# A change to a kernel

A Trainium2 kernel in raw Bass. Each change is traced through the code before it is run; then its result is given, and at the end why.

## The inputs

From the reference program:

~~~python
D_MODEL = 1024
BATCH = 1
SEQ = 512
DEPTH = 2
N_A = DEPTH // 2
N_B = DEPTH - N_A
N_VRES = max(N_A - 1, 0)
HEAD_DIM = 64
N_HEADS = D_MODEL // HEAD_DIM
D_FF = 4 * D_MODEL
DECAY_LORA = 64
AAA_LORA = 64
MV_LORA = 32
GATE_LORA = 160
Q_BLOCK = 128
N_MOD = 6
NORM_EPS = 1e-6
GN_EPS = 64e-5
L2_EPS = 1e-12
CTX_LEN = 256
GRID_W = 64
N_MIXERS = 2
EXPAND = 2
D_INNER = EXPAND * D_MODEL
MLSTM_HEADS = 4
MLSTM_HEAD_DIM = D_INNER // MLSTM_HEADS
CHUNK = 64
CONV_K = 3
FOURIER_GROUPS = 8
FOURIER_GROUP_DIM = D_INNER // FOURIER_GROUPS
N_MLSTM_LAYERS = (DEPTH + 1) // 2
N_FOURIER_LAYERS = DEPTH // 2
LAST_MLSTM = ((DEPTH - 1) // N_MIXERS) * N_MIXERS
EPS = 1e-6
H = MLSTM_HEADS
DH = MLSTM_HEAD_DIM
_drawn_inputs = setup_inputs
def setup_inputs(seed=0):
    out = dict(first_inputs(seed))
    for name, value in second_inputs(seed + 1).items():
        if name != "x":
            out[name + "_2"] = value
    return out
def setup_inputs(seed=0):
    import zlib
    import numpy as np
    out = dict(_drawn_inputs(seed))
    spreads = {}
    factors = {'rw_w1': 8.0,
     'rw_w2': 8.0,
     'rw_kk': 3.925,
     'rw_ka': 3.745,
     'rw_lnw': 4.175,
     'rw_lnb': 6.234,
     'kv_norm_g': 8.0,
     'kv_mod_b': 8.0,
     'kv_kg': 8.0,
     'fx_qg': 8.0,
     'm_conv_b_2': 2.97,
     'm_b_i_2': 8.0}
    for name, (base, spread) in spreads.items():
        noise = np.random.default_rng([zlib.crc32(name.encode()), seed]).standard_normal(out[name].shape)
        drawn = base * np.exp(spread * noise) if base else spread * noise
        out[name] = __import__('jax').numpy.asarray(drawn.astype(out[name].dtype))
    for name, factor in factors.items():
        out[name] = (out[name] * factor).astype(out[name].dtype)
    return out
~~~

## The kernel

This version passes the check below. Parts that the changes do not touch are left out, as marked.

~~~python
from contextlib import ExitStack
import numpy as np
import concourse.bass as bass
from concourse import mybir
F32 = mybir.dt.float32
F32R = mybir.dt.float32r
ACT = mybir.ActivationFunctionType
ALU = mybir.AluOpType
AX = mybir.AxisListType
ds = bass.ds
P = 128
T = 512
D = 1024
KT = D // P
TX = 256
TA = TX + T
# ... lines 17 to 19 left out
CH = 64
# ... lines 21 to 46 left out
        up, down = x["mlp_up"][i], x["mlp_down"][i]
# ... lines 48 to 131 left out
    same = i[:, None] // 64 == i[None] // 64
# ... lines 133 to 189 left out
        at = 0
# ... lines 191 to 204 left out
    def up(self, sem):
        self.made[sem] = self.made.get(sem, 0) + 1
        self.latest = sem
        return sem, 1
# ... lines 209 to 218 left out
    def need(self, sem, k=1):
        self.took[sem] = self.took.get(sem, 0) + k
        return sem, self.book.base.get(sem, 0) + self.took[sem]
# ... lines 222 to 255 left out
    def sem(self, name):
        if name not in self.sems:
            self.sems[name] = self.ctx.enter_context(self.nc.semaphore(name))
        return self.sems[name]
# ... lines 260 to 280 left out
def program(nc, A, out, plan, vat, cat):
    ctx = ExitStack()
    with ctx:
        book = Book(nc, ctx)
        PE, AC, VE, GP, SP = book.engines
        sem = book.sem
        signal = book.flag
        def fixed(name, shape, dt=F32):
            return ctx.enter_context(nc.sbuf_tensor(name, shape, dt))
# ... lines 290 to 311 left out
        def tiles(name, at, n=None, dt=F32, shape=None):
            shape = shape or [P, n, T]
            words = int(np.prod(shape[1:]))
            assert at * T + words <= NT * T, (name, at, words, NT)
            if name not in named:
                named[name] = nc.alloc_sbuf_tensor_at(name, shape, dt, offset=off0 + at * 2048)
            return named[name]
        ps = ctx.enter_context(nc.psum_tensor("ps", [P, 8, 512], F32))
# ... lines 320 to 325 left out
        ident, ones, head = C("ident"), C("ones"), C("head")
        raws = [kind for kind, _, n in plan for _ in range(n)]
        source, firsts, at = [], {}, {"split": 0, "made": 0}
# ... lines 329 to 374 left out
        def split_weights(pool, upto):
            upto = min(upto, n_split)
            while sent["pool"] < upto:
                q = r = sent["pool"]
                n = 1 if q < SPL or q - SPL < turn["done"] else upto - q
                def one(k, i):
# ... lines 381 to 386 left out
                    pool.tensor_tensor(wlo[:, s], wraw[:, f], whi[:, s].bitcast(F32),
                                       ALU.subtract).then_inc(w_split, 1)
# ... lines 389 to 405 left out
        def block_of(e, q, i, xhi, xlo, nk, width, tokens=((0, T),), k0=0, first=True, final=True, m0=0, mn=None,
                     open_bank=None, tell=True, bank_free=None, tile_ready=None):
            s = q % SPL
            turn["begun"] = max(turn["begun"], q + 1)
            wh = whi[:, s, :nk * width].rearrange("p (k c) -> p k c", k=nk)
            wl = wlo[:, s, :nk * width].rearrange("p (k c) -> p k c", k=nk)
            e.wait_ge(w_split, q + i + 1)
            told = not tell
            for m in range(width // P if mn is None else mn):
                for a, (t0, nt) in enumerate(tokens):
                    if open_bank is None or first:
                        b = turn["acc"] % turn["banks"]
                        turn["acc"] += 1
                        for w in (bank_free() if bank_free else PE.again(acc_free[b])):
                            e.wait_ge(*w)
                        if open_bank is not None:
                            open_bank[m] = b
                    else:
                        b = open_bank[m]
                    mc = slice((m0 + m) * P, (m0 + m + 1) * P)
                    for k in range(nk):
                        if tile_ready and m == 0 and a == 0:
                            e.wait_ge(*tile_ready(k))
                        passes = ((wh, xhi), (wh, xlo), (wl, xhi))
                        for j, (w, x) in enumerate(passes):
                            o = e.matmul(ps[:, b, :nt], w[:, k, mc], x[:, k0 + k, t0:t0 + nt],
                                         start=first and k == 0 and j == 0,
                                         stop=final and k == nk - 1 and j == 2)
                            if not told:
                                o.then_inc(w_used, 1)
                                told = True
                    if final:
                        o.then_inc(*PE.up(acc_ready))
        def block_by_tile(e, q, xhi, xlo, tile_ready, tokens=((0, T),), bank_free=None):
# ... lines 440 to 451 left out
            for k in range(KT):
                for w in tile_ready(k):
                    e.wait_ge(*w)
                for a, (m, t0, nt, b) in enumerate(accs):
# ... lines 456 to 461 left out
                    if k == KT - 1:
                        o.then_inc(*PE.up(acc_ready))
        def tokens_of(e, q, i, xhi, xlo, nk=8, width=256):
# ... lines 465 to 468 left out
            for t in range(T // P):
# ... lines 470 to 480 left out
                o.then_inc(*PE.up(acc_ready))
# ... lines 482 to 496 left out
        def square(e, k, src, squared, summed, ring=None):
# ... lines 498 to 506 left out
        def root(e, rooted, at=7):
# ... lines 508 to 517 left out
        def norm_of_x(gain, shift, fresh=True):
# ... lines 519 to 531 left out
            def on_dve(e):
# ... lines 533 to 535 left out
                for k in range(KT + 1):
# ... lines 537 to 541 left out
                    if k:
                        e.wait_ge(*rounded.at(k))
                        e.scalar_tensor_tensor(hl[:, k - 1], ps[:, 4 + (k - 1) % 3], shift(k - 1),
                                               hh[:, k - 1].bitcast(F32), ALU.add, ALU.subtract).then_inc(*parted.inc())
# ... lines 546 to 674 left out
        with nc.Block() as block:
# ... lines 676 to 683 left out
            decays, decayed, step = signal("decays_made"), signal("tile_decayed"), signal("own_step")
# ... lines 685 to 757 left out
            def _(dve):
# ... lines 759 to 768 left out
                def mix_low(n):
                    j, k = mixes[n]
                    dve.wait_ge(*mix_high.at(n + 1))
                    dve.tensor_tensor(mix_to[j][1][:, k], ps[:, 5 + n % 2], mix_to[j][0][:, k].bitcast(F32),
                                      ALU.subtract).then_inc(*mix_ready.inc())
# ... lines 774 to 782 left out
                def hidden_low(n, x, lo, hi):
                    dve.wait_ge(*hid_high.at(n + 1))
                    dve.tensor_tensor(lo, x, hi.bitcast(F32), ALU.subtract).then_inc(*hid_ready.inc())
                def stepped(o):
                    o.then_inc(*step.inc())
# ... lines 788 to 791 left out
                def inverse_lengths(j):
# ... lines 793 to 796 left out
                    dve.wait_ge(*step.at(n))
                    dve.reciprocal(part(kk_inv[:, 1]), part(kk_inv[:, 0])).then_inc(*kk_inverted.inc())
                def decay(g):
# ... lines 800 to 818 left out
                    dve.wait_ge(*step.at(n))
                    m = stepped(dve.tensor_tensor(ps[:, 5], ps[:, 5], ax, ALU.mult))
                    dve.wait_ge(*step.at(m))
# ... lines 822 to 857 left out
            def _(act):
# ... lines 859 to 879 left out
                def read_out(dst, func, bias=0.0, rows=slice(0, P)):
                    b = bank()
                    act.wait_ge(*AC.need(acc_ready))
                    act.activation(dst, ps[rows, b], func, bias=bias).then_inc(*AC.up(acc_free[b]))
# ... lines 884 to 963 left out
        d_blk, d_inv, d_turn = (nc.dram_tensor(n, (2, P, 1024), F32, kind="Internal").ap()
# ... lines 965 to 1011 left out
        before = {name: order[i - 7][0] for i, (name, _) in enumerate(order) if i >= 7}
# ... lines 1013 to 1082 left out
        with nc.Block() as block:
# ... lines 1084 to 1113 left out
            def project_tensor(pe):
# ... lines 1115 to 1119 left out
                pe.wait_ge(*PE.need(sem("x_ready"), KT))
# ... lines 1121 to 1142 left out
            def project_vector(dve):
# ... lines 1144 to 1153 left out
                for k in range(KT + 1):
# ... lines 1155 to 1161 left out
                    if k:
                        dve.wait_ge(*VE.need(sem("rounded")))
                        dve.tensor_tensor(hl[:, k - 1], yg[:, (k - 1) % 2], hh[:, k - 1].bitcast(F32),
                                          ALU.subtract).then_inc(*VE.up(sem("x_ready")))
# ... lines 1166 to 1189 left out
            def _(sp):
# ... lines 1191 to 1193 left out
                def blocks_out(hf):
                    sp.wait_ge(*by_dve.at(nth["GB", 4 * hf + 3, 1][1]))
                    src = arena[:, A_t(4 * hf):A_t(4 * hf) + 4].rearrange("p a (i t) -> p (a i) t", t=CH)
                    for q in range(4):
                        dst = d_blk[hf, 32 * q:32 * q + 32].rearrange("i (s t) -> s i t", t=32)
                        sp.dma_start(dst, src[32 * q:32 * q + 32, :, 32 * (q % 2):32 * (q % 2) + 32]).then_inc(*blk_out.dma())
# ... lines 1200 to 1202 left out
                def inverse_back(hf):
# ... lines 1204 to 1209 left out
                    dst = arena[:, A_t(4 * hf):A_t(4 * hf) + 4].rearrange("p a (i t) -> p (a i) t", t=CH)
                    for q in range(4):
                        src = d_inv[hf, 32 * q:32 * q + 32].rearrange("i (s t) -> s i t", t=32)
                        sp.dma_start(dst[32 * q:32 * q + 32, :, 32 * (q % 2):32 * (q % 2) + 32], src).then_inc(*inv_in.dma())
# ... lines 1214 to 1252 left out
            def _(pe):
# ... lines 1254 to 1344 left out
                def corrected(p):
                    begin(("FG", p, 0), ("FG", p, 1), after=(("T12", p // 2),))
                    step = AT_t(p) - AV_t(p)
# ... lines 1348 to 1356 left out
                def transfer(p):
                    begin(("EP", p, 0), ("EP", p, 1), after=(("FG", p, 0), ("FG", p, 1)))
                    step = BT_t(p) - RB_t(p)
# ... lines 1360 to 1476 left out
            def _(act):
# ... lines 1478 to 1480 left out
                def copied(unit, dst):
                    act.activation(dst, source(unit), ACT.Copy).then_inc(*by_act.inc())
# ... lines 1483 to 1552 left out
            def _(dve):
# ... lines 1554 to 1566 left out
                def masked(unit, planes):
                    h = unit[2]
                    src = source(unit).rearrange("p (c a t) -> p c a t", a=2, t=CH)
                    dst = planes.rearrange("p a (c h t) -> p c a h t", h=2, t=CH)[:, :, :, h]
                    mask = C("mrec").rearrange("p (b a t) -> p b a t", b=1, a=2).broadcast_to([P, 4, 2, CH])
                    taken(dve.tensor_tensor(dst, src, mask, ALU.mult))
                def front(p):
                    step = RB_t(p) - A_t(p)
# ... lines 1575 to 1682 left out
        def mlp_phase(layer, gain_no, context=False):
# ... lines 1684 to 1686 left out
            with nc.Block() as block:
# ... lines 1688 to 1841 left out
                def _(dve):
                    def up_tile(n):
# ... lines 1844 to 1846 left out
                        dve.tensor_tensor(midl[n // KT % 2][:, n % KT], rsq[:, n % 4],
                                          midh[n // KT % 2][:, n % KT].bitcast(F32), ALU.subtract).then_inc(*mid_low.inc())
# ... lines 1849 to 1900 left out
        with nc.Block() as block:
# ... lines 1902 to 1941 left out
            def _(dve):
# ... lines 1943 to 1949 left out
                dve.tensor_tensor(f16[:, 2], f16[:, 2], f16[:, 1], ALU.subtract).then_inc(*VE.up(chain))
# ... lines 1951 to 1971 left out
        sums = fixed("sums", [P, 4, 2, 4])
# ... lines 1973 to 1975 left out
        with nc.Block() as block:
# ... lines 1977 to 2005 left out
            def _(pe):
                made = [0]
                def bank_free():
# ... lines 2009 to 2190 left out
            def _(dve):
                def low_of(j):
                    dve.wait_ge(*root_high.at(j + 1))
                    dve.tensor_tensor(rms_split[LOW, j], lengths[j][:], rms_split[:16, j].bitcast(F32), ALU.subtract).then_inc(*rows_made.inc())
# ... lines 2195 to 2223 left out
                def part(i):
                    dve.wait_ge(*rounded.at(i + 1))
                    dve.tensor_tensor(ol[:, i], otile[:], oh[:, i].bitcast(F32), ALU.subtract).then_inc(*parted.inc())
# ... lines 2227 to 2265 left out
        h2h, h2l = (tiles(n, a, dt=F32R, shape=[P, KT, TA]) for n, a in (("h2h", 8), ("h2l", 20)))
        LAT = slice(TX, TA)
# ... lines 2268 to 2284 left out
        spans = ((0, TX), (TX, T))
# ... lines 2286 to 2289 left out
        for h in range(HM):
# ... lines 2291 to 2295 left out
            for i, n in enumerate(score_order(h)):
                order += [("s", h, n)] + [("v", HM - 1, i)] * (h == HM - 2)
        place = {what: j for j, what in enumerate(order)}
        parted_tiles = [what for what in order if what[0] == "q"]
        low_place = {what: j for j, what in enumerate(parted_tiles)}
        read_place = {what: j for j, what in enumerate(
            w for w in order if w not in low_place and w[:2] != ("v", HM - 1))}
        phase_start()
        with nc.Block() as block:
# ... lines 2305 to 2324 left out
            CX = slice(0, TX)
            def h_of(n):
                what, k = h_items[n]
                if what == "ctx":
                    return ctx_sb[:, k], coef[:, 6, k:k + 1], ps[:, 6, :TX], ada0[:, 1, k:k + 1], k, CX, TX
                return x_sb[:, k], lat_gain[:, k:k + 1], ps[:, 7], ada0[:, 0, k:k + 1], k, LAT, T
# ... lines 2331 to 2337 left out
            def _(sp):
                sp.wait_ge(*x_final.at(KT))
                sp.dma_start(d_keep, x_sb[:]).then_inc(*x_kept.dma())
                load_weights(sp, firsts["qk0"][0])
# ... lines 2342 to 2346 left out
            def _(pool):
                def low(h, m):
                    pool.wait_ge(*xc_high(h, m))
                    pool.tensor_tensor(xcl[:, m], xcs[m], xch[:, m].bitcast(F32),
                                       ALU.subtract).then_inc(*GP.up(sem("xc_ready")))
                split_weights(pool, firsts["xm1"][1] + 1)
                low(0, 0)
                low(0, 1)
                split_weights(pool, firsts["xm1"][1] + 2)
                low(0, 2)
                split_weights(pool, firsts["qk0"][1] + 1)
                low(0, 3)
                split_weights(pool, firsts["qk3"][1] + 1)
                split_weights(pool, ahead(*names)[1])
            @block.tensor
            def _(pe):
                made = [0]
                def bank_free():
                    made[0] += 1
                    return [taken(*order[made[0] - 1 - NACC])] if made[0] > NACC else []
                def tile_bank():
                    b = turn["acc"] % turn["banks"]
                    turn["acc"] += 1
                    for w in bank_free():
                        pe.wait_ge(*w)
                    return b
                def turn_values(h, n):
                    b = tile_bank()
                    for m in range(4):
                        o = pe.transpose(ps[:, b, P * m:P * m + P], xms[h % 2][:, m, P * n:P * n + P], ident)
                    o.then_inc(*PE.up(acc_ready))
                def xm_of(h):
                    if h == 0:
                        block_by_tile(pe, firsts["xm0"][1], h2h, h2l, h_ready, tokens=spans, bank_free=bank_free)
                        block_of(pe, firsts["xm0"][1] + 1, 0, h2h, h2l, KT, 256, tokens=spans, bank_free=bank_free)
                        return
                    for m in range(4):
                        block_of(pe, firsts[f"xm{h}"][1] + m // 2, 0, h2h, h2l, KT, 256, tokens=spans, m0=m % 2, mn=1,
                                 tell=m % 2 == 0, bank_free=bank_free)
# ... lines 2386 to 2390 left out
                for to, sp_, of in ((7, spread2, stat2[:, 2]), (6, spread, stat[:, 1])):
# ... lines 2392 to 2394 left out
                    for t in range(4):
                        o = pe.matmul(ps[:, to, P * t:P * t + P], of[:, t:t + 1].broadcast_to([P, P]), ident, start=True, stop=True)
# ... lines 2397 to 2399 left out
                for h in range(HM):
# ... lines 2401 to 2403 left out
                    if h < HM - 1:
                        pe.wait_ge(*PE.need(sem("xc_ready"), 4))
                    qb = firsts[f"qk{h}"][1]
                    qk_hi, qk_lo = (w[:, qb % SPL].rearrange("p (k c) -> p k c", k=4) for w in (whi, wlo))
                    pe.wait_ge(w_split, qb + 1)
                    for m in range(4):
                        b = tile_bank()
                        for k in range(4):
                            if h == HM - 1 and m == 0:
                                pe.wait_ge(*last_low[0].at(k + 1))
                            for j, (w, x) in enumerate(((qk_hi, xch), (qk_hi, xcl), (qk_lo, xch))):
                                o = pe.matmul(ps[:, b], w[:, k, P * m:P * m + P], x[:, k, LAT], start=k == 0 and j == 0,
# ... lines 2416 to 2418 left out
                        o.then_inc(*PE.up(acc_ready))
# ... lines 2420 to 2425 left out
                    for b, (t0, nt_) in zip((4, 5), spans):
                        for j, src in enumerate((xm, xch, xcl)):
# ... lines 2428 to 2434 left out
                    for i, s in enumerate(score_order(h)):
                        b = tile_bank()
                        for m in range(4):
                            for j, (x, q) in enumerate(((xch, qh), (xch, ql), (xcl, qh))):
                                o = pe.matmul(ps[:, b], x[:, m, P * s:P * s + P], q[:, m], start=m == 0 and j == 0,
                                              stop=m == 3 and j == 2)
                        o.then_inc(*PE.up(acc_ready))
# ... lines 2442 to 2444 left out
            def _(act):
                def read_out(dst, n, **kw):
                    b = bank()
                    act.wait_ge(*AC.need(acc_ready))
                    act.activation(dst, ps[:, b, :n], ACT.Copy, **kw).then_inc(*AC.up(acc_taken))
# ... lines 2450 to 2452 left out
                def silu(h, m):
# ... lines 2454 to 2456 left out
                    act.dma_start(d_x[h, :, m], xcs[m][:, LAT]).then_inc(*AC.up16(sem(f"skip_sent{m}")))
                def high_x(m, part=slice(0, TA)):
# ... lines 2459 to 2467 left out
                def high_of(dst):
                    b = bank()
                    act.wait_ge(*AC.need(acc_ready))
                    act.activation(dst, ps[:, b].rearrange("p (k c) -> p k c", c=P), ACT.Copy).then_inc(*high_made.inc())
                def round_h(n):
                    src, gain, norm, shift, k, part, width = h_of(n)
                    act.wait_ge(*scaled.at(n + 1))
                    act.activation(h2h[:, k, part], ps[:, 4 + n % 2, :width], ACT.Identity, bias=shift).then_inc(*rounded.inc())
# ... lines 2476 to 2492 left out
                for h in range(HM):
# ... lines 2494 to 2512 left out
                    for i, s in enumerate(score_order(h)):
                        read_out(ssb[:, s], T, scale=KS)
                        if h == HM - 2:
# ... lines 2516 to 2519 left out
                            if i == 3:
                                for m in range(4):
                                    high_x(m, LAT)
# ... lines 2523 to 2533 left out
            def _(dve):
# ... lines 2535 to 2540 left out
                def part_h(n):
                    src, gain, norm, shift, k, part, width = h_of(n)
                    dve.wait_ge(*rounded.at(n + 1))
                    dve.scalar_tensor_tensor(h2l[:, k, part], ps[:, 4 + n % 2, :width], shift, h2h[:, k, part].bitcast(F32),
                                             ALU.add, ALU.subtract).then_inc(*parted.inc())
# ... lines 2546 to 2572 left out
                conv_acc = ps[:, 6:8].rearrange("p b t -> p (b t)")[:, :TA]
                def conv(h, m, beside=None):
# ... lines 2575 to 2584 left out
                    def add(kh, kw, dst, src):
                        dve.wait_ge(*VE.last())
                        dve.scalar_tensor_tensor(dst, src, w(kh, kw), dst, ALU.mult, ALU.add).then_inc(*VE.up(chain))
                    dve.tensor_scalar(y, z, w(1, 1), None, ALU.mult).then_inc(*VE.up(chain))
                    add(1, 0, y[:, 1:TX], z[:, 0:TX - 1])
                    add(1, 2, y[:, 0:TX - 1], z[:, 1:TX])
                    yr = y[:, LAT].rearrange("p (r c) -> p r c", c=64)
                    zr = z[:, LAT].rearrange("p (r c) -> p r c", c=64)
                    for tap, (kh, kw) in enumerate((a, b) for a in range(3) for b in range(3) if (a, b) != (1, 1)):
# ... lines 2594 to 2612 left out
                def last_lows(j, part):
                    for m in range(4):
                        dve.wait_ge(*xc_high(HM - 1 + j, m))
                        dve.tensor_tensor(xcl[:, m, part], xcs[m][:, part], xch[:, m, part].bitcast(F32),
                                          ALU.subtract).then_inc(*last_low[j].inc())
                def low(h, m):
                    dve.wait_ge(*xc_high(h, m))
                    dve.tensor_tensor(xcl[:, m], xcs[m], xch[:, m].bitcast(F32),
                                      ALU.subtract).then_inc(*VE.up(sem("xc_ready")))
                def low_of(what, h, n):
# ... lines 2623 to 2627 left out
                    dve.tensor_tensor(lo, ps[:, place[what, h, n] % NACC].rearrange("p (k c) -> p k c", c=P), hi.bitcast(F32),
                                      ALU.subtract).then_inc(*low_made.inc())
                for m in range(4):
                    conv(0, m)
                for h in range(HM):
# ... lines 2633 to 2640 left out
                    else:
# ... lines 2642 to 2644 left out
                        last_lows(0, LAT)
                        for n in range(4, 6):
                            value_sum(h, n)
                            value_read(h, n)
                        last_lows(1, CX)
                        for n in range(4):
                            low_of("q", h, n)
                    dve.wait_ge(*gates_made.at(h + 1))
                    dve.tensor_tensor(gacc[:, :TX], gacc[:, :TX], ps[:, 4, :TX], ALU.add).then_inc(*VE.up(chain))
# ... lines 2654 to 2667 stand in the diff
        mb = tiles("mb", 32, 2)
        wt, hsq = tiles("wt", 4, 2), tiles("hsq", 38, 2)
        hb = tiles("hb0", 0, 4), tiles("hb1", 70, 4)
        o_out = tiles("o_out", 0, 4)
        d_o = nc.dram_tensor("d_o", (P, ET, T), F32, kind="Internal").ap()
        y_sb = tiles("y_sb", 32, 16)
        skip_sb = tiles("skip_sb", 48, 16)
# ... lines 2675 to 2682 left out
        def wide_out(e, name, y_low, squared, added, summed):
            def two_tiles(j):
                open_bank = {}
                for k in range(2):
                    if j == 0:
                        e.wait_ge(*y_low.at(KT * (k + 1)))
                    block_of(e, firsts[name][1] + 2 * j + k, 0, yh, yl, KT, 256, k0=KT * k, first=k == 0,
# ... lines 2690 to 2697 left out
        with nc.Block() as block:
# ... lines 2699 to 2707 left out
            def load_y(e, g):
                four = slice(4 * g, 4 * g + 4)
# ... lines 2710 to 2742 left out
            def _(pe):
                def spread(i, n):
                    if i and n == 0:
                        pe.wait_ge(*PE.need(sem("spread_taken"), 2))
                    rr = slice(32 * n, 32 * n + 4)
                    one = ident[rr, 32 * n + i:32 * n + i + 1].broadcast_to([4, P])
                    pe.matmul(ps[:, 6 + n], one, nmax[rr], start=True, stop=True).then_inc(*PE.up(sem("spread")))
                def sums(i, some):
                    for s, d in some:
                        t0, t1 = region(d, s)
                        g = 64 * d + 32 * (s % 2)
                        pe.wait_ge(*PE.need(sem("sw_ready")))
                        o = pe.matmul(ps[g:g + 32, 4, t0:t1], ones[:, :32], sw[d][:, s, t0:t1], start=s < 2, stop=s >= 4)
                    o.then_inc(*PE.up(sem("den")))
                def den_columns():
                    pe.wait_ge(*PE.need(sem("den_rows_out")))
                    for t in range(4):
                        o = pe.matmul(ps[:, 5, 2 * t:2 * t + 2], den_rows[:, P * t:P * t + P], C("half"), start=True, stop=True)
                    o.then_inc(*PE.up(sem("den_turned")))
                def spread_inverse():
                    pe.wait_ge(*PE.need(sem("divisors")))
                    for d in range(2):
                        for t in range(4):
                            o = pe.matmul(ps[:, 5 - d, P * t:P * t + P], den_col[:, 2, t, d:d + 1].broadcast_to([P, P]), ident,
                                          start=True, stop=True)
                    o.then_inc(*PE.up(sem("inverse_spread")))
                def square_sum_of(m, bank_):
                    pe.wait_ge(*PE.need(sem("h_squared")))
# ... lines 2771 to 2773 left out
                    o.then_inc(*PE.up(sem("h_square_used")))
                def spread_dev(bank_):
                    pe.wait_ge(*PE.need(sem("dev_inverse")))
                    for t in range(4):
                        o = pe.matmul(ps[:, bank_, P * t:P * t + P], stat[:, 1, t:t + 1].broadcast_to([P, P]), ident,
                                      start=True, stop=True)
                    o.then_inc(*PE.up(sem("dev_spread")))
                def values(m, first=0, last=6):
                    if first == 0:
                        pe.wait_ge(*PE.need(sem(f"v_in{m}"), 16))
                    for s in range(first, last):
                        if m == 0:
                            pe.wait_ge(*PE.need(sem("p_ready2")))
                        o = pe.matmul(ps[:, m], vld[:, s, P * m:P * m + P], pp[:, s], start=s == 0, stop=s == 5)
                        if m == 3 and s < 5:
                            o.then_inc(*PE.up(sem("p_used")))
                    if last == 6:
                        o.then_inc(*PE.up(sem("h_done")))
                made = [0]
                def o_bank():
                    made[0] += 1
# ... lines 2795 to 2824 stand in the diff
                            square_sum_of(s - 1, 3)
                    if i:
                        spread_dev(3)
                    values(1)
                    values(2)
                    if more:
                        sums(i + 1, parts)
                    if i:
                        pe.wait_ge(*PE.need(sem("h_normed")))
                    values(3, 0, 2)
                    if more:
                        den_columns()
                    values(3, 2, 4)
                    if more:
                        spread_inverse()
# ... lines 2840 to 2843 left out
                    if not more:
                        pe.wait_ge(*PE.need(sem("h_taken"), 4 * HM))
                        block_of(pe, firsts["z"][1], 0, h2h, h2l, KT, 256, tokens=((TX, T),))
                        for m in range(4):
                            square_sum_of(m, 4)
                q = firsts["z"][1] + 1
                block_of(pe, q, 0, h2h, h2l, KT, 256, tokens=((TX, T),), mn=1)
                spread_dev(4)
                block_of(pe, q, 0, h2h, h2l, KT, 256, tokens=((TX, T),), m0=1, mn=1, tell=False)
                linear(pe, "z", h2h, h2l, part=(2, 8), tokens=((TX, T),))
                wide_out(pe, "mo", y_low, squared, added, summed)
            @block.scalar
            def _(act):
# ... lines 2857 to 2859 left out
                def exps(i, a, b):
                    for n in range(a, b):
# ... lines 2862 to 2867 left out
                        if s >= 2:
                            diag = slice(P * (s - 2), P * (s - 1))
# ... lines 2870 to 2873 left out
                        if t1 > t0:
                            o = act.activation(wt[:, n % 2, t0:t1], mb[:, d, t0:t1], ACT.Exp, bias=gcol[:, d, s, i:i + 1])
# ... lines 2876 to 2882 left out
                def magnitudes():
                    act.wait_ge(*AC.need(sem("den_turned")))
                    act.activation(den_col[:, 0].rearrange("p t d -> p (t d)"), ps[:, 5, :8],
                                   ACT.Abs).then_inc(*AC.up(sem("den_abs")))
# ... lines 2887 to 2897 left out
                def keep_o(n):
                    r = n % 4
                    act.wait_ge(*AC.need(acc_ready))
                    if n >= 4:
                        act.wait_ge(*o_kept[r].at(16 * (n // 4)))
                    act.activation(o_out[:, r], ps[:, r], ACT.Sigmoid).then_inc(*o_read.inc())
                    act.wait_ge(*o_read.at(n + 1))
                    act.dma_start(d_o[:, n], o_out[:, r]).then_inc(*o_kept[r].dma())
                act.wait_ge(*AC.need(sem("gz_ready"), 2))
                act.activation(gl[:], gz[:], ACT.Abs).then_inc(*AC.up(sem("gl")))
                act.wait_ge(*AC.last())
# ... lines 2909 to 2929 stand in the diff
                        act.wait_ge(*AC.need(sem("divisors")))
                        spread_taken(0)
                        spread_taken(1)
                        exps(i + 1, 0, 4)
                    result(i, 0)
                    if more:
                        exps(i + 1, 4, 12)
# ... lines 2937 to 2942 left out
                    if more:
                        magnitudes()
# ... lines 2945 to 2978 left out
            def _(dve):
                def step(o, s=None):
                    o.then_inc(*VE.up(s or sem("dve")))
                    dve.wait_ge(*VE.last())
                def weights(i):
                    dve.wait_ge(*VE.need(sem("spread_taken"), 2))
                    dve.wait_ge(*VE.need(sem("s_in"), 16))
                    def log_weight(n):
                        s, d = parts[n]
                        diag = slice(P * (s - 2), P * (s - 1))
                        dve.scalar_tensor_tensor(wt[:, n % 2, diag], mb[:, d, diag], gcol[:, d, s, i:i + 1],
                                                 C(("later", "causal")[d]), ALU.add, ALU.add).then_inc(*VE.up(sem("w_log")))
                    for n, (s, d) in enumerate(parts):
                        t0, t1 = region(d, s)
                        if n + 1 < len(parts) and parts[n + 1][0] >= 2:
                            log_weight(n + 1)
                        dve.wait_ge(*VE.need(sem("w_exp")))
                        step(dve.tensor_tensor(sw[d][:, s, t0:t1], wt[:, n % 2, t0:t1], sld[:, s, t0:t1], ALU.mult),
                             sem("sw_ready"))
                def divisors(i):
# ... lines 2999 to 3005 stand in the diff
                    em = [ps[:, 5 - d] for d in range(2)]
                    for s in range(6):
                        f0, r1 = region(0, s)[0], region(1, s)[1]
                        if last_values:
                            dve.wait_ge(*(VE.need(sem("p_used")) if s < 5 else VE.need(sem("h_done"), 4)))
                        step(dve.tensor_tensor(pp[:, s, f0:], sw[0][:, s, f0:], em[0][:, f0:], ALU.mult))
# ... lines 3012 to 3014 left out
                        step(dve.tensor_tensor(sw[1][:, s, f0:r1], sw[1][:, s, f0:r1], em[1][:, f0:r1], ALU.mult))
# ... lines 3016 to 3025 left out
                def ordered(dst, src, d, parts=((0, TX), (TX, TA))):
                    for a, b in parts:
                        view = src[:, a:b]
                        step(dve.tensor_copy(dst[:, a:b], view[:, ::-1] if d else view))
                for b, (t0, nt_) in zip((6, 7), spans):
                    dve.wait_ge(*gates_summed.at(b - 5))
# ... lines 3032 to 3056 stand in the diff
                    divided(i > 0)
                    if i:
                        normed(i - 1)
                    if i + 1 < HM:
                        weights(i + 1)
                        divisors(i + 1)
                normed(HM - 1)
                for i in range(4):
# ... lines 3065 to 3079 left out
                    for j in range(4):
                        n = 4 * i + j
                        dve.wait_ge(*VE.need(sem("y_high")))
                        dve.tensor_tensor(yl[:, n], ps[:, 4 + j], yh[:, n].bitcast(F32), ALU.subtract).then_inc(*y_low.inc())
# ... lines 3084 to 3092 left out
        with nc.Block() as block:
# ... lines 3094 to 3116 left out
            def _(pe):
                made = [0]
                def bank_free():
                    made[0] += 1
                    return [u_read.at(made[0] - NACC)] if made[0] > NACC else []
                def project(g):
                    if g == 0:
                        block_by_tile(pe, firsts["fu"][1], hh, hl, normed, bank_free=bank_free)
                        return
                    block_of(pe, firsts["fu"][1] + g, 0, hh, hl, KT, 256, bank_free=bank_free)
                def channels(g):
                    pe.wait_ge(*u_read.at(2 * g + 2))
                    for t in range(2):
# ... lines 3130 to 3132 left out
                        for at, to, cols in ((P * t, slice(0, P + 1), slice(0, P + 1)),
                                             (HC + (P - 1) * t, slice(P + 1, HC), slice(P + 1, HC))):
# ... lines 3135 to 3235 left out
            def _(dve):
                def fold(g):
                    for k in range(2):
# ... lines 3239 to 3245 left out
                        dve.tensor_tensor(u[:, HC:], ps[:, b, 1:2 * P], late, ALU.subtract).then_inc(*u_read.inc())
# ... lines 3247 to 3249 left out
                def positions(g):
                    dve.wait_ge(*sin_read.at(g + 1))
                    dve.wait_ge(*cos_done.at(g + 1))
                    for m, op in enumerate((ALU.add, ALU.subtract)):
# ... lines 3254 to 3267 left out
                for i in range(4):
# ... lines 3269 to 3272 left out
                    for j in range(4):
                        n = 4 * i + j
                        dve.wait_ge(*y_high.at(n + 1))
                        dve.tensor_tensor(yl[:, n], ps[:, 4 + j], yh[:, n].bitcast(F32), ALU.subtract).then_inc(*y_low.inc())
# ... lines 3277 to 3314 left out
~~~

## The check

Each version is built for the chip and then run in the instruction-level simulator with its race detector on. The run must end, and the outputs must be finite and agree with the reference within bounds. A version can fail by a data race, a semaphore race, a deadlock, NaN or inf, wrong values, a read of memory that it has not written, or a refusal by the build. The simulator fills memory that was never written with NaN and refuses most reads of bytes that still belong to an earlier tile.

## Change 1, to the kernel above

~~~diff
--- before.py
+++ after.py
@@ -2654,14 +2654,17 @@
                     dve.tensor_tensor(gacc[:, LAT], gacc[:, LAT], ps[:, 5],
                                       ALU.add).then_inc(*VE.up(sem("gates_read")))
         gz, gl = tiles("gz", 55, shape=[P, TA]), tiles("gl", 57, shape=[P, TA])
-        li, lf, bcum, gdir, mrun = (tiles(n, 59 + 3 * j, shape=[4, 2, TA]) for j, n in enumerate(
+        li, lf, bcum, gdir, mrun = (tiles(n, 59 + 3 * j, shape=[36, TA]) for j, n in enumerate(
             ("li", "lf", "bcum", "gdir", "mrun")))
-        one4 = tiles("one4", 38, shape=[4, TA])
-        gnat = tiles("gnat", 32, shape=[4, 2, TA])
-        nmax, nm = tiles("nmax", 35, shape=[36, T]), tiles("nm", 6, shape=[4, 2, T])
+        one36 = tiles("one36", 38, shape=[36, TA])
+        gnat = tiles("gnat", 32, shape=[36, TA])
+        nmax, nm = tiles("nmax", 35, shape=[36, T]), tiles("nm", 6, shape=[36, T])
+        def way(d):
+            return slice(32 * d, 32 * d + 4)
         gate_cols = fixed("gate_cols", [P, 80])
-        gcol = gate_cols[:, :48].rearrange("p (d s h) -> p d s h", d=2, s=6)
-        floor, den_col = fixed("floor", [P, 4, 2, 4]), fixed("den_col", [P, 3, 4, 2])
+        by_way = gate_cols[:].rearrange("p (d c) -> p d c", d=2)
+        gcol = by_way[:, :, :24].rearrange("p d (s h) -> p d s h", s=6)
+        floor, den_col = fixed("floor", [P, 2, 4, 4]), fixed("den_col", [P, 3, 4, 2])
         den_rows = tiles("den_rows", 34, shape=[P, T])
         sld, vld, pp = tiles("sld", 40, 6), tiles("vld", 46, 6), tiles("pp", 64, 6)
         sw = tiles("swf", 52, 6), tiles("swr", 58, 6)
@@ -2795,30 +2798,33 @@
                     return [o_read.at(made[0] - NACC)] if made[0] > NACC else []
                 for b, (t0, nt_) in zip((6, 7), spans):
                     pe.matmul(ps[:, b, :nt_], C("gates"), gacc[:, t0:t0 + nt_], start=True, stop=True).then_inc(*gates_summed.inc())
-                for j in range(8):
+                for j in range(7):
                     block_of(pe, firsts["o"][1] + j, 0, h2h, h2l, KT, 256, tokens=((TX, T),), bank_free=o_bank)
-                    if j == 4:
+                    if j == 3:
                         pe.wait_ge(*PE.need(sem("gate_rows"), 4))
                         for d in range(2):
                             for s in range(6):
-                                o = pe.transpose(ps[:, 5, 24 * d + 4 * s:24 * d + 4 * s + 4], gnat[:, d, P * s:P * s + P],
-                                                 ident[:4, :4])
+                                o = pe.transpose(ps[:, 4 + d, 4 * s:4 * s + 4], gnat[way(d), P * s:P * s + P],
+                                                 ident[way(d), way(d)])
                             for t in range(4):
-                                c = 48 + 8 * t + 4 * d
-                                o = pe.transpose(ps[:, 5, c:c + 4], nm[:, d, P * t:P * t + P], ident[:4, :4])
-                        o.then_inc(*PE.up(sem("g_turned")))
+                                c = 24 + 4 * t
+                                o = pe.transpose(ps[:, 4 + d, c:c + 4], nm[way(d), P * t:P * t + P], ident[way(d), way(d)])
+                            o.then_inc(*PE.up(sem("g_turned")))
                         spread(0, 0)
                         spread(0, 1)
-                    if j == 6:
+                    if j == 5:
                         sums(0, parts)
+                den_columns()
+                block_of(pe, firsts["o"][1] + 7, 0, h2h, h2l, KT, 256, tokens=((TX, T),), mn=1, bank_free=o_bank)
+                spread_inverse()
+                block_of(pe, firsts["o"][1] + 7, 0, h2h, h2l, KT, 256, tokens=((TX, T),), m0=1, mn=1, tell=False,
+                         bank_free=o_bank)
                 for i in range(HM):
                     more = i + 1 < HM
                     if i == 0:
-                        den_columns()
                         spread(1, 0)
                         spread(1, 1)
                         pe.wait_ge(*o_read.at(ET))
-                        spread_inverse()
                     for s in range(6):
                         values(0, s, s + 1)
                         if i and 1 <= s < 5:
@@ -2909,21 +2915,23 @@
                 act.activation(gl[:], gl[:], ACT.Exp, scale=-1.0).then_inc(*AC.up(sem("gl")))
                 act.wait_ge(*AC.last())
                 act.activation(gl[:], gl[:], ACT.Ln, bias=1.0).then_inc(*AC.up(sem("gl")))
-                for n in range(10):
+                for n in range(8):
                     keep_o(n)
                 spread_taken(0)
                 spread_taken(1)
                 act.wait_ge(*AC.need(sem("gcol_ready")))
-                act.activation(floor[:].rearrange("p t d h -> p (t d h)"), gate_cols[:, 48:],
+                act.activation(floor[:].rearrange("p d t h -> p d (t h)"), by_way[:, :, 24:],
                                ACT.Exp).then_inc(*AC.up(sem("floor_ready")))
                 act.wait_ge(sem("spread_taken"), book.base.get(sem("spread_taken"), 0) + 2)
                 exps(0, 0, 12)
-                for n in range(10, 14):
+                for n in range(8, 12):
                     keep_o(n)
                 den_read()
+                for n in range(12, 14):
+                    keep_o(n)
+                magnitudes()
                 for n in range(14, ET):
                     keep_o(n)
-                magnitudes()
                 for i in range(HM):
                     more = i + 1 < HM
                     if more:
@@ -2999,7 +3007,7 @@
                     dve.wait_ge(*VE.need(sem("den_abs")))
                     if i == 0:
                         dve.wait_ge(*VE.need(sem("floor_ready")))
-                    step(dve.tensor_tensor(den_col[:, 1], den_col[:, 0], floor[:, :, :, i], ALU.max))
+                    step(dve.tensor_tensor(den_col[:, 1], den_col[:, 0], floor[:].rearrange("p d t h -> p t d h")[:, :, :, i], ALU.max))
                     step(dve.reciprocal(den_col[:, 2], den_col[:, 1]), sem("divisors"))
                 def divided(last_values):
                     dve.wait_ge(*VE.need(sem("inverse_spread")))
@@ -3032,25 +3040,27 @@
                     o = dve.tensor_scalar(gz[:, t0:t0 + nt_], ps[:, b, :nt_], V("bif", 0), None, ALU.add)
                     o.then_inc(*VE.up(sem("gz_ready")))
                 dve.wait_ge(*VE.last())
-                dve.memset(one4[:], 1.0).then_inc(*VE.up(sem("dve")))
+                for tile_, value in ((one36, 1.0), (li, 0.0), (lf, 0.0)):
+                    dve.memset(tile_[:], value).then_inc(*VE.up(sem("dve")))
                 dve.wait_ge(*VE.need(sem("gl"), 3))
                 step(dve.tensor_scalar(gacc[:], gz[:], 0.0, None, ALU.min))
                 step(dve.tensor_tensor(gl[:], gacc[:], gl[:], ALU.subtract))
+                for d in range(2):
+                    ordered(li[way(d)], gz[64 * d:64 * d + 4], d)
+                    ordered(lf[way(d)], gl[64 * d + 32:64 * d + 36], d)
+                step(dve.tensor_tensor_scan(bcum[:], one36[:], lf[:], 0.0, ALU.mult, ALU.add))
                 dve.wait_ge(*all_sent("s_sent"))
+                step(dve.tensor_tensor(gdir[:], li[:], bcum[:], ALU.subtract))
+                step(dve.tensor_tensor_scan(mrun[:], gdir[:], gdir[:], 0.0, ALU.max, ALU.max))
+                step(dve.tensor_tensor(li[:], bcum[:], mrun[:], ALU.add))
                 for d in range(2):
-                    ordered(li[:, d], gz[64 * d:64 * d + 4], d)
-                    ordered(lf[:, d], gl[64 * d + 32:64 * d + 36], d)
-                    step(dve.tensor_tensor_scan(bcum[:, d], one4[:], lf[:, d], 0.0, ALU.mult, ALU.add))
-                    step(dve.tensor_tensor(gdir[:, d], li[:, d], bcum[:, d], ALU.subtract))
-                    step(dve.tensor_tensor_scan(mrun[:, d], gdir[:, d], gdir[:, d], 0.0, ALU.max, ALU.max))
-                    step(dve.tensor_tensor(li[:, d], bcum[:, d], mrun[:, d], ALU.add))
-                    ordered(gnat[:, d], gdir[:, d], d)
-                    for dst, src in ((nmax[32 * d:32 * d + 4], mrun), (nm[:, d], li)):
-                        view = src[:, d, LAT]
+                    ordered(gnat[way(d)], gdir[way(d)], d)
+                    for dst, src in ((nmax[way(d)], mrun), (nm[way(d)], li)):
+                        view = src[way(d), LAT]
                         step(dve.tensor_scalar(dst, view[:, ::-1] if d else view, -1.0, None, ALU.mult),
                              sem("gate_rows"))
-                dve.wait_ge(*VE.need(sem("g_turned")))
-                step(dve.tensor_copy(gate_cols[:], ps[:, 5, :80]), sem("gcol_ready"))
+                dve.wait_ge(*VE.need(sem("g_turned"), 2))
+                step(dve.tensor_copy(by_way, ps[:, 4:6, :40]), sem("gcol_ready"))
                 weights(0)
                 divisors(0)
                 for i in range(HM):
~~~

### Trace

1. Hunks, in order.
- Hunk 1: `li, lf, bcum, gdir, mrun`, `gnat`, `nm` and `one36` become 36-partition tiles, with direction d on partitions `way(d)` = 0:4 or 32:36. `gate_cols` is viewed as `by_way` [P,2,40], and `floor` becomes [P,2,4,4].
- Hunk 2 (PE): the loop runs 7 blocks. The transposes move to j==3 and write banks 4 and 5, with two `g_turned` increments. `sums` moves to j==5. `den_columns` and `spread_inverse` move before the head loop, around two halves of block 7.
- Hunk 3 (ACT): the `keep_o` groups become 0..7, 8..11, 12..13 and 14..15. `magnitudes` follows group 12..13, and the `floor` view changes.
- Hunk 4: `divisors` reads the rearranged `floor`.
- Hunk 5 (DVE): three memsets stand in place of the one of `one4`, and the scans run on all 36 rows. The `s_sent` wait moves below the writes of `li`, `lf` and `bcum`. The copy waits for `g_turned` twice and reads `ps[:, 4:6, :40]`.

2. Placement. The offset is `off0 + at * 2048`, so one slot is 512 words. TA = 256 + 512 = 768 words, which is 1.5 slots. `li` starts at 59, `lf` at 62, `bcum` at 65, `gdir` at 68, `mrun` at 71. They now end at 60.5, 63.5, 66.5, 69.5 and 72.5; before, each filled three slots. `one36` keeps 38 to 39.5, `gnat` covers 32 to 33.5, `nm` covers 6 to 7. No tile grows along the free axis. Each now spans partitions 0..35 instead of 0..3.

3. Moved wait. In the old code `dve.wait_ge(*all_sent("s_sent"))` stood before every write of `li`, `lf` and `bcum`. The order is now: memsets of `li` and `lf`, the `ordered` copies, the scan into `bcum`, then the wait, then the first write of `gdir`. Does an `s_sent` DMA still read slots 59 to 66.5? The scores are written by `read_out(ssb[:, s], T, scale=KS)`, and the placement of `ssb` and its DMA are left out. The printed lines give two hints. `gz` (55) and `gl` (57) were already written before the wait in the passing code. The wait now stands exactly before slot 68, which fits a score buffer at 67 or above. The printed lines show no overlap, so this stays an open risk rather than a finding.

4. Are the unused rows 4..31 defined? `li` and `lf` are memset to 0 and `one36` to 1 over all 36 rows. On rows 4..31, `bcum` = 0, `gdir` = 0 − 0, `mrun` = 0 and `li` = 0, all finite. `gnat`, `nm` and `nmax` are written and read only through `way(d)`; `spread` reads `nmax[rr]` with the same slices. No unwritten row is read.

5. Same-engine order on DVE. The memsets increment `dve` with no wait directly behind them. The later `step` waits on `VE.last()`, which is semaphore `dve` at a count including the memsets, so `ordered(li[way(d)], ...)` follows their completion. Each `ordered` copy is a `step`, so the `bcum` scan sees `lf` finished. Two-input instructions (`li`/`bcum`, `one36`/`lf`, `bcum`/`mrun`) all start at partition 0, so no quadrant mismatch arises. For d = 1 the copies go from partition 64 or 96 to partition 32, all quadrant starts.

6. Transposes. For d = 1 the input `gnat[32:36, ...]` and `ident[32:36, 32:36]` both start at partition 32, a legal tile row. That is a different row tile from d = 0. The Trainium skill, "PSUM — Partial Sum Buffer", states that different row tiles must not access one bank at the same time. The change sends d = 0 to bank 4 and d = 1 to bank 5, which keeps these two apart. Columns 4s run 0..23 and c = 24 + 4t runs 24..39, so 40 columns are written per bank, exactly `ps[:, 4:6, :40]`. `gate_rows` receives 2 × 2 = 4 increments and PE needs 4. `g_turned` receives 2 and DVE needs 2.

7. Bank 4 is new here. Its earlier reader is the previous phase's `gacc` add, and `gate_rows` comes later on DVE, so that read is done. `keep_o` uses `ps[:, n % 4]`, so the `o` blocks stay in banks 0..3. Does `sums(0)` overwrite bank 4 before the copy has read it? Each matmul waits for `sw_ready`, raised in `weights(0)`, which DVE runs after the `step` on `gcol_ready`. That wait closes it. Bank 5 in `den_columns` comes later still.

8. PE/ACT chain, two tiles per block, NACC = 4.
- Blocks 0..3 give tiles 0..7, and ACT keeps 0..7. Tile 7 needs `o_read` 4.
- PE waits `gate_rows`, which needs `gl` 3, and ACT issues that before any `keep_o`.
- `spread(0, ·)` feeds `spread_taken`.
- Blocks 4 and 5 (tiles 8..11) need `o_read` 5..8, already reached.
- `sums(0)` needs `sw_ready`, from `exps(0, 0, 12)`, which ACT runs before keep 8.
- Block 6 (tiles 12, 13) needs `o_read` 9 and 10, from keeps 8 and 9.
- `den_columns` needs `den_rows_out`, from `den_read` after keep 11.
- Tile 14 needs `o_read` 11.
- `spread_inverse` needs `divisors`, which needs `den_abs` from `magnitudes`, after keep 13 and `den_turned`. Both are earlier on PE.
- Tile 15 needs `o_read` 12.

No cycle forms. Tiles total 14 + 1 + 1 = 16. Block 7 increments `w_used` once, since the second half passes `tell=False`.

9. `spread_inverse` writes banks 5 and 4. ACT's read of bank 5 (`magnitudes`) and of bank 4 (`den_read`, earlier on ACT) lie behind the chain `den_abs` → `divisors`. `divided(0)` can now start before `o_read` reaches 16. It reads banks 4 and 5 while tile 15 and the keeps use banks 0..3. It writes `pp` (64 to 70) and `sw[1]` (58 to 64), while `o_out` sits at 0 to 4 and `h2h`/`h2l` at 8 to 32, so nothing collides. Its overwrite of the gate tiles follows their DVE readers by `step`. `values(0)` still waits on `o_read.at(ET)` before writing bank 0. The `divisors` waits on PE and ACT keep their counts.

10. Layout. `by_way[:, d, :24]` holds column 4s + h, matching `gcol[:, d, s, i]`. `by_way[:, d, 24:]` holds 4t + h, matching `floor` as `p d (t h)`. The rearranged `floor` slice is [P, t, d], the shape of `den_col[:, 0]`. The arithmetic per direction is unchanged.

11. Forecast. Counts, banks and layouts agree, and no fault follows from the printed lines. The riskiest printed access is `sums(0)` writing bank 4 after the gate copy, closed by `pe.wait_ge(*PE.need(sem("sw_ready")))`. The remaining risk is a race on slots 59 to 66.5 from step 3, resting on unseen lines. A pass is forecast.

Verdict before the run: it passes the check (chance of passing: 66 in 100).

### Result

The version passed the check. It also gave the right result on a Trainium2 chip.

## Why change 1 passed

A near version failed with a data race:

~~~text
PsumBankConflict: PSUM bank conflict (core 0): PE WRITE(ps) and the earlier PE WRITE(ps) both use PSUM bank 5, partitions 0-31, and nothing orders them: the earlier instruction is PE instruction #9658 and engine PE is only synchronized with PE instructions through #9553. PSUM collision: two Tensor Engine matmuls from different row tiles (stationary operands at SBUF partitions 0 and 32, tiling mode 32x128) write the same PSUM bank quadrant (partitions 0-127 and 0-127) without ordering. The PE array runs different row tiles of one tiling mode concurrently; on trn2 this is NRT error 1004 (PSUM_COLLISION) at 4 or more fp32 columns per matmul and silently wrong sums at 1-2 columns.
[cut]
~~~

From that version to this one (the hunks that bear on the fault; 2 others are left out):

~~~diff
--- before.py
+++ after.py
@@ -2663,6 +2663,7 @@
             return slice(32 * d, 32 * d + 4)
         gate_cols = fixed("gate_cols", [P, 80])
-        gcol = gate_cols[:, :48].rearrange("p (d s h) -> p d s h", d=2, s=6)
-        floor, den_col = fixed("floor", [P, 4, 2, 4]), fixed("den_col", [P, 3, 4, 2])
+        by_way = gate_cols[:].rearrange("p (d c) -> p d c", d=2)
+        gcol = by_way[:, :, :24].rearrange("p d (s h) -> p d s h", s=6)
+        floor, den_col = fixed("floor", [P, 2, 4, 4]), fixed("den_col", [P, 3, 4, 2])
         den_rows = tiles("den_rows", 34, shape=[P, T])
         sld, vld, pp = tiles("sld", 40, 6), tiles("vld", 46, 6), tiles("pp", 64, 6)
@@ -2798,28 +2799,31 @@
                 for b, (t0, nt_) in zip((6, 7), spans):
                     pe.matmul(ps[:, b, :nt_], C("gates"), gacc[:, t0:t0 + nt_], start=True, stop=True).then_inc(*gates_summed.inc())
-                for j in range(8):
+                for j in range(7):
                     block_of(pe, firsts["o"][1] + j, 0, h2h, h2l, KT, 256, tokens=((TX, T),), bank_free=o_bank)
-                    if j == 4:
+                    if j == 3:
                         pe.wait_ge(*PE.need(sem("gate_rows"), 4))
                         for d in range(2):
                             for s in range(6):
-                                o = pe.transpose(ps[:, 5, 24 * d + 4 * s:24 * d + 4 * s + 4], gnat[way(d), P * s:P * s + P],
+                                o = pe.transpose(ps[:, 4 + d, 4 * s:4 * s + 4], gnat[way(d), P * s:P * s + P],
                                                  ident[way(d), way(d)])
                             for t in range(4):
-                                c = 48 + 8 * t + 4 * d
-                                o = pe.transpose(ps[:, 5, c:c + 4], nm[way(d), P * t:P * t + P], ident[way(d), way(d)])
-                        o.then_inc(*PE.up(sem("g_turned")))
+                                c = 24 + 4 * t
+                                o = pe.transpose(ps[:, 4 + d, c:c + 4], nm[way(d), P * t:P * t + P], ident[way(d), way(d)])
+                            o.then_inc(*PE.up(sem("g_turned")))
                         spread(0, 0)
                         spread(0, 1)
-                    if j == 6:
+                    if j == 5:
                         sums(0, parts)
+                den_columns()
+                block_of(pe, firsts["o"][1] + 7, 0, h2h, h2l, KT, 256, tokens=((TX, T),), mn=1, bank_free=o_bank)
+                spread_inverse()
+                block_of(pe, firsts["o"][1] + 7, 0, h2h, h2l, KT, 256, tokens=((TX, T),), m0=1, mn=1, tell=False,
+                         bank_free=o_bank)
                 for i in range(HM):
                     more = i + 1 < HM
                     if i == 0:
-                        den_columns()
                         spread(1, 0)
                         spread(1, 1)
                         pe.wait_ge(*o_read.at(ET))
-                        spread_inverse()
                     for s in range(6):
                         values(0, s, s + 1)
@@ -3054,6 +3060,6 @@
                         step(dve.tensor_scalar(dst, view[:, ::-1] if d else view, -1.0, None, ALU.mult),
                              sem("gate_rows"))
-                dve.wait_ge(*VE.need(sem("g_turned")))
-                step(dve.tensor_copy(gate_cols[:], ps[:, 5, :80]), sem("gcol_ready"))
+                dve.wait_ge(*VE.need(sem("g_turned"), 2))
+                step(dve.tensor_copy(by_way, ps[:, 4:6, :40]), sem("gcol_ready"))
                 weights(0)
                 divisors(0)
~~~

The change puts direction d on partitions `way(d)`, 0:4 or 32:36, so the transposes of `gnat[way(d), ...]` and `nm[way(d), ...]` run on two row tiles, at partitions 0 and 32. The Trainium skill, "PSUM — Partial Sum Buffer", states that different row tiles must not access one bank at the same time and that software has to keep them apart. The message gives the same rule.

The kernel before the change wrote everything into bank 5 safely, because `gnat[:, d, ...]` and `ident[:4, :4]` start at partition 0 for both d: one row tile.

The near version had the `way(d)` operands but kept `ps[:, 5, 24 * d + 4 * s:...]` and `ps[:, 5, c:c + 4]`. Its message reports two PE writes to bank 5 with stationary operands at partitions 0 and 32, #9658 unordered with the later one, PE being synchronized only through #9553. Among the printed lines, only the d = 0 and d = 1 transposes write bank 5 from 32-row tiles at partitions 0 and 32, and no wait stands between them. Each writes 4 fp32 columns, the width at which the message gives error 1004.

The output `ps[:, 4 + d, ...]` closes this: d = 0 takes bank 4 and d = 1 bank 5. Each bank holds 24 + 16 = 40 columns, read as `ps[:, 4:6, :40]` after two `g_turned` increments.

The trace in hindsight. Step 6 decided it: it saw that `way(1)` makes a second row tile and that `4 + d` gives each tile its own bank, the fault of the near version. 

Step 3 rested on the left-out placement of `ssb` and guessed a buffer at slot 67 or above; the clean run with the race detector settles that the writes before the `s_sent` wait met no race, without confirming the guess. Step 8 assumed NACC = 4 and used the left-out bodies of `den_read`, `spread_taken` and part of `exps`. Step 9 relied on `den_read` reading bank 4. The run ended, so that chain has no cycle.

To carry over. When a change moves a matmul or transpose operand to another start partition such as 32, list the PSUM bank and quadrant that each row tile writes, and check that unordered TensorE writes from different row tiles of one tiling mode land in different banks or different quadrants; disjoint columns of one bank quadrant are not enough.
